# A change to a kernel

A Trainium2 kernel in raw Bass. Each change is traced through the code before it is run; then its result is given, and at the end why.

## The inputs

From the reference program:

~~~python
D_MODEL = 1024
BATCH = 1
SEQ = 2048
DEPTH = 1
DEC_BATCH = 8
DEC_SEQ = 8
PAST_LEN = 1024
PAGE_SIZE = 128
DILATED_GROUPS = ((128, 1), (512, 4), (2048, 16))
N_GROUPS = 3
HEADS_PER_GROUP = 4
HEAD_DIM_A = 64
N_HEADS_A = N_GROUPS * HEADS_PER_GROUP
WIDTH_A = N_HEADS_A * HEAD_DIM_A
STEPS_BACK = 128
A_BLOCK = 128
N_HEADS_B = 6
HEAD_DIM_B = 128
WIDTH_B = N_HEADS_B * HEAD_DIM_B
CONV_WIDTH = 4
CONV_DIM = 3 * WIDTH_B
GDN_CHUNK = 64
COL_QA = 0
COL_KA = COL_QA + WIDTH_A
COL_VA = COL_KA + WIDTH_A
COL_ZA = COL_VA + WIDTH_A
COL_QKVB = COL_ZA + WIDTH_A
COL_ZB = COL_QKVB + CONV_DIM
COL_AB = COL_ZB + WIDTH_B
COL_BB = COL_AB + N_HEADS_B
COL_GA = COL_BB + N_HEADS_B
COL_GB = COL_GA + D_MODEL
IN_WIDTH = COL_GB + D_MODEL
DEEPNORM_ALPHA = (2 * DEPTH) ** 0.25
DEEPNORM_BETA = (8 * DEPTH) ** -0.25
LN_EPS = 1e-5
RMS_EPS = 1e-6
kernel_name = 'dilated_swa_gated_deltanet_hybrid_step'
_drawn_inputs = setup_inputs
def setup_inputs(seed: int = 0) -> dict:
    key = jax.random.key(seed)
    ks = jax.random.split(key, 21)
    f32 = jnp.float32
    nrm = lambda k, shape, s: jax.random.normal(k, shape, f32) * s
    win_len = [min(w, PAST_LEN) for (w, _) in DILATED_GROUPS]
    win_shape = lambda L: (DEPTH, DEC_BATCH, L, 2, HEADS_PER_GROUP, HEAD_DIM_A)
    dt = jnp.exp(jax.random.uniform(ks[14], (DEPTH, N_HEADS_B), f32, np.log(1e-3), np.log(1e-1)))
    return {
        'x_prompt': nrm(ks[0], (BATCH, SEQ, D_MODEL), 1.0),
        'x_sample': nrm(ks[1], (DEC_BATCH, DEC_SEQ, D_MODEL), 1.0),
        'c_prompt': nrm(ks[2], (BATCH, D_MODEL), 1.0),
        'c_sample': nrm(ks[3], (DEC_BATCH, D_MODEL), 1.0),
        'cache_win1': nrm(ks[4], win_shape(win_len[0]), 1.0),
        'cache_win2': nrm(ks[5], win_shape(win_len[1]), 1.0),
        'cache_win3': nrm(ks[6], win_shape(win_len[2]), 1.0),
        'state_gdn': nrm(ks[7], (DEPTH, DEC_BATCH, N_HEADS_B, HEAD_DIM_B, HEAD_DIM_B), 0.2),
        'state_conv': nrm(ks[8], (DEPTH, DEC_BATCH, CONV_WIDTH - 1, CONV_DIM), 1.0),
        'w_ada': nrm(ks[9], (DEPTH, D_MODEL, 3 * D_MODEL), 0.5 * D_MODEL ** -0.5),
        'b_ada': nrm(ks[10], (DEPTH, 3 * D_MODEL), 0.01),
        'w_in': nrm(ks[11], (DEPTH, D_MODEL, IN_WIDTH), D_MODEL ** -0.5),
        'conv_w': nrm(ks[12], (DEPTH, CONV_WIDTH, CONV_DIM), CONV_WIDTH ** -0.5),
        'a_log': jnp.log(jax.random.uniform(ks[13], (DEPTH, N_HEADS_B), f32, 1.0, 16.0)),
        'dt_bias': dt + jnp.log(-jnp.expm1(-dt)),
        'gdn_norm': 1.0 + nrm(ks[15], (DEPTH, HEAD_DIM_B), 0.02),
        'w_out_a': nrm(ks[16], (DEPTH, WIDTH_A, D_MODEL), WIDTH_A ** -0.5),
        'w_out_b': nrm(ks[17], (DEPTH, WIDTH_B, D_MODEL), WIDTH_B ** -0.5),
        'w_o': nrm(ks[18], (DEPTH, D_MODEL, D_MODEL), DEEPNORM_BETA * D_MODEL ** -0.5),
        'ln_g': 1.0 + nrm(ks[19], (DEPTH, D_MODEL), 0.02),
        'ln_b': nrm(ks[20], (DEPTH, D_MODEL), 0.02),
    }
def setup_inputs(seed=0):
    import zlib
    import numpy as np
    out = dict(_drawn_inputs(seed))
    spreads = {}
    factors = {'cache_win1': 8.0,
     'cache_win2': 8.0,
     'cache_win3': 8.0,
     'gdn_norm': 8.0,
     'w_out_a': 4.192,
     'ln_g': 2.839,
     'ln_b': 2.949}
    for name, (base, spread) in spreads.items():
        noise = np.random.default_rng([zlib.crc32(name.encode()), seed]).standard_normal(out[name].shape)
        drawn = base * np.exp(spread * noise) if base else spread * noise
        out[name] = __import__('jax').numpy.asarray(drawn.astype(out[name].dtype))
    for name, factor in factors.items():
        out[name] = (out[name] * factor).astype(out[name].dtype)
    return out
~~~

## The kernel

This version passes the check below. Parts that the changes do not touch are left out, as marked.

~~~python
from contextlib import ExitStack
import numpy as np
import concourse.bass as bass
from concourse import mybir
F32 = mybir.dt.float32
F32R = mybir.dt.float32r
ALU = mybir.AluOpType
ACT = mybir.ActivationFunctionType
AX = mybir.AxisListType
P = 128
D = 1024
KT = D // P
SEQ = 2048
NSEQ, TS = 8, 8
SAMP = NSEQ * TS
# ... lines 16 to 18 left out
NG = len(GROUPS)
HPG, DH = 4, 64
# ... lines 21 to 28 left out
KEPT = tuple(len(p) for p in SEEN)
# ... lines 30 to 32 left out
NBLK = SEQ // P
# ... lines 34 to 55 left out
def modulate(nc, t, h_hi, h_lo):
    with ExitStack() as ctx:
        sb = lambda name, shape, dt=F32: ctx.enter_context(nc.sbuf_tensor(name, shape, dt))
# ... lines 59 to 112 left out
        def _(act):
            act.wait_ge(small_in, 48)
            act.activation(sc[:, :, :], c_sb[:, :, :], ACT.Silu).then_inc(silu_done, 1)
            for k in range(KT):
                act.wait_ge(h_step, 3 * k + 3)
                act.activation(h_hi[:, k, :], x_in[:, k % 2, :], ACT.Copy).then_inc(hi_done, 1)
# ... lines 119 to 141 left out
def project_features(nc, t, h_hi, h_lo):
    PAIRS = FT // 2
    seg, at = {}, 0
# ... lines 145 to 147 left out
    with ExitStack() as ctx:
        sb = lambda name, shape, dt=F32: ctx.enter_context(nc.sbuf_tensor(name, shape, dt))
# ... lines 150 to 168 left out
        first = lambda i: isinstance(i, int) and i == 0
        @block.sync
        def _(sp):
            def load(i, j, is_conv):
# ... lines 173 to 176 left out
                if is_conv:
# ... lines 178 to 180 left out
                    sp.dma_start(side[:, j, :], t["conv_side"][bass.ds(2 * i + j, 1)].rearrange("a p n -> p (a n)")
# ... lines 182 to 184 left out
            with sp.Fori(1, seg["conv"][1]) as i:
                for j in range(2):
                    load(i, j, True)
            with sp.Fori(seg["conv"][1], PAIRS) as i:
# ... lines 189 to 191 left out
        def _(pe):
            def pair(i):
                for j in range(2):
                    pe.wait_ge(lo_done[j], i + 1)
                    for c, (at, n) in enumerate(CHUNKS):
                        if not (first(i) and j == 0):
                            pe.wait_ge(bank_read[c], 2 * i + j)
                        for k in range(KT):
                            cols = slice(k * P, (k + 1) * P)
                            last = mm3(pe, ps[:, c, 0:n], (w_hi[:, j, cols], w_lo[:, j, cols]),
                                       (h_hi[:, k, at:at + n], h_lo[:, k, at:at + n]), k == 0, k == KT - 1)
                        last.then_inc(bank_full[c], 1)
            pair(0)
            with pe.Fori(1, PAIRS) as i:
                pair(i)
        @block.scalar
        def _(act):
            def split(i, j):
                act.wait_ge(raw_loaded[j], 16 * (i + 1))
                if not first(i):
                    act.wait_ge(bank_full[-1], 2 * i + j - 1)
                act.activation(w_hi[:, j, :], w_raw[:, j, :], ACT.Copy).then_inc(hi_done[j], 1)
            def empty(i, j, func, is_conv):
                if is_conv:
                    act.wait_ge(side_loaded[j], 16 * (i + 1))
                    if not first(i):
# ... lines 218 to 220 left out
                    act.activation(ext[:, :, 0:U_PRE], side[:, j, TAPS:].rearrange("p (s e) -> p s e", e=U_PRE),
                                   ACT.Copy).then_inc(state_put, 1)
                else:
                    act.wait_ge(stored[j], 16 * i)
                for c, (at, n) in enumerate(CHUNKS):
                    act.wait_ge(bank_full[c], 2 * i + j + 1)
                    if not is_conv:
                        last = act.activation(stage[:, j, at:at + n], ps[:, c, 0:n], func)
                    else:
                        m = min(n, SEQ - at)
                        last = act.activation(stage[:, j, U_PRE + at:U_PRE + at + m], ps[:, c, 0:m], func)
# ... lines 232 to 240 left out
            for j in range(2):
                empty(0, j, ACT.Copy, True), split(1, j), silu(0, j)
            with act.Fori(1, hi) as i:
                for j in range(2):
                    empty(i, j, ACT.Copy, True), split(i + 1, j), silu(i, j)
            for name, func in (("q", ACT.Copy), ("k", ACT.Copy), ("z", ACT.Silu)):
                with act.Fori(*seg[name]) as i:
                    for j in range(2):
                        empty(i, j, func, False), split(i + 1, j)
            with act.Fori(seg["g"][0], PAIRS - 1) as i:
# ... lines 251 to 255 left out
        def _(dve):
# ... lines 257 to 259 left out
            def convolve(i, j):
# ... lines 261 to 263 left out
                if not first(i):
# ... lines 265 to 283 left out
            with dve.Fori(1, seg["conv"][1]) as i:
                for j in range(2):
                    split(i + 1, j), convolve(i, j)
            with dve.Fori(seg["conv"][1] + 1, PAIRS) as i:
# ... lines 288 to 290 left out
        def _(pool):
            pool.memset(stage[:, :, 0:U_PRE], 0.0).then_inc(pad_zero, 1)
            def store(dst, i, j, base):
                for c in range(len(CHUNKS)):
                    pool.wait_ge(bank_read[c], 2 * i + j + 1)
                pool.dma_start(dst[bass.ds(2 * i + j - 2 * base, 1)].rearrange("a p n -> p (a n)"),
                               stage[:, j, 0:NT]).then_inc(stored[j], 16)
            def store_conv(i, j):
                for c in range(len(CHUNKS)):
                    pool.wait_ge(bank_read[c], 2 * i + j + 1)
                pool.dma_start(t["conv_tail"][bass.ds(2 * i + j, 1)].rearrange("a p n -> p (a n)"),
                               stage[:, j, U_SAMP - U_PRE:U_W]).then_inc(stored[j], 16)
                pool.wait_ge(conv_silu, 2 * i + j + 1)
                pool.dma_start(t["conv_d"][bass.ds(2 * i + j, 1)].rearrange("a p n -> p (a n)"),
                               conv[:, j, :]).then_inc(conv_stored[j], 16)
            with pool.Fori(*seg["conv"]) as i:
                for j in range(2):
                    store_conv(i, j)
            for name, dst in (("q", "q_d"), ("k", "k_T"), ("z", "z_d"), ("g", "g_d")):
                with pool.Fori(*seg[name]) as i:
                    for j in range(2):
                        store(t[dst], i, j, seg[name][0])
# ... lines 313 to 315 left out
def project_values(nc, t, h_hi, h_lo, ab):
    NB = NBLK + 1
    with ExitStack() as ctx:
        sb = lambda name, shape, dt=F32: ctx.enter_context(nc.sbuf_tensor(name, shape, dt))
# ... lines 320 to 338 left out
        def view(x, g, i, j):
            a, b, s = BLOCKS[g]
            if s == 1:
                return x[:, :, bass.ds(a * i + b * j, P)]
            if s == 4:
                return x[:, :, 512 * j:512 * (j + 1)].rearrange("p k (m s) -> p k m s", s=4)[:, :, :, bass.ds(i, 1)]
            return x[:, :, 0:SEQ].rearrange("p k (m s) -> p k m s", s=16)[:, :, :, bass.ds(4 * i + j, 1)]
        def rounds(eng, g, body):
            if g == 0:
                body(0)
            with eng.Fori(1 if g == 0 else 0, PASS) as i:
                body(i)
        zero = lambda u: isinstance(u, int) and u == 0
# ... lines 352 to 358 left out
        def _(pe):
            def tile(g, u, s, n):
                pe.wait_ge(hi_put[s], u + 1)
                pe.wait_ge(lo_put[s], u + 1)
                if not (isinstance(u, int) and u == 0):
# ... lines 364 to 376 left out
        def put(eng, copy, dst, src, done):
            for g in range(NG):
                def four(i):
                    for j in range(4):
                        s, u = j % 2, use(g, i, j)
                        if not zero(u):
                            eng.wait_ge(full[s], u)
                        v = view(src, g, i, j)
                        o = dst[:, s] if len(v.shape) == 3 else dst[:, s].unsqueeze(3)
                        copy(o, f32(v)).then_inc(done[s], 1)
                rounds(eng, g, four)
                eng.wait_ge(full[0], use(g, PASS, 0))
                copy(dst[:, 0, :, 0:SAMP], f32(src[:, :, SEQ:])).then_inc(done[0], 1)
                yield g
        @block.scalar
        def _(act):
            def split(g):
# ... lines 394 to 397 left out
                act.activation(wv_hi[:, :, :], wv_raw[:, :, :], ACT.Copy).then_inc(w_hi_done, 1)
            split(0)
            for g in put(act, lambda o, i: act.activation(o, i, ACT.Copy), x_hi, h_hi, hi_put):
# ... lines 401 to 403 left out
        def _(dve):
# ... lines 405 to 407 left out
            def empty(g, u, s, b, samples=False):
                dve.wait_ge(full[s], u + 1)
                rows = SAMP if samples else P
                if not (isinstance(u, int) and u == 0):
                    dve.wait_ge(stored[s], 16 * u)
                if g == 0:
                    dve.tensor_copy(ab[0:rows, bass.ds(b, 1), :], ps[0:rows, s, GW:VW].unsqueeze(1)).then_inc(ab_read[s], 1)
                dve.tensor_copy(v_out[0:rows, s, :], ps[0:rows, s, 0:GW]).then_inc(read[s], 1)
            def put_one(g, i, j):
# ... lines 417 to 420 left out
                o = x_lo[:, s] if len(v.shape) == 3 else x_lo[:, s].unsqueeze(3)
# ... lines 422 to 435 left out
        def _(pool):
            for g in range(NG):
                with pool.Fori(0, PASS) as i:
                    for j in range(4):
                        pool.wait_ge(read[j % 2], use(g, i, j) + 1)
                        pool.dma_start(t["v_out"][g, bass.ds(4 * i + j, 1)].rearrange("a p n -> p (a n)"),
                                       v_out[:, j % 2, :]).then_inc(stored[j % 2], 16)
                pool.wait_ge(read[0], use(g, PASS, 0) + 1)
                pool.dma_start(t["v_new"][g], v_out[0:SAMP, 0, :]).then_inc(stored[0], 16)
            for j in range(2):
                pool.wait_ge(stored[j], 16 * base(NG, j))
NSTAT = 2 * HPG
PAIR = 2 * DH
NP_ = HPG // 2
NPT = NG * NP_
MASKED = -1.0e30
def attend_prompt(nc, t):
    with ExitStack() as ctx:
        sb = lambda name, shape, dt=F32: ctx.enter_context(nc.sbuf_tensor(name, shape, dt))
        pb = lambda name, shape: ctx.enter_context(nc.psum_tensor(name, shape, F32))
        sem = t["sem"]
        q_sb = sb("q_sb", [P, NG, NP_, SEQ])
        k_sb = sb("k_sb", [P, NG, NP_, SEQ])
# ... lines 459 to 467 stand in the diff
        turnstile = sb("turnstile", [P, NP_])
        rows = sb("rows", [P, NBLK, GW])
        stats = sb("stats", [P, NG, NBLK, NSTAT])
        ps_s = [pb(f"ps_s{p}", [P, 2, 2 * P]) for p in range(NP_)]
        ps_t = [pb(f"ps_t{p}", [P, 4, P]) for p in range(NP_)]
        ps_o = pb("ps_o", [P, HPG, DH])
        const_in, zeroed = sem("const_in"), sem("q_zeroed")
        qk_in = [sem(f"qk_in{g}") for g in range(NG)]
        v_in = [sem(f"v_in{g}") for g in range(NG)]
        stat_put = sem("stat_put")
        q_put, neg_put, o_full, o_read = sem("q_put"), sem("neg_put"), sem("o_full"), sem("o_read")
        s_full = [sem(f"s_full{p}") for p in range(NP_)]
        s_read = [sem(f"s_read{p}") for p in range(NP_)]
        exp_done = [sem(f"exp_done{p}") for p in range(NP_)]
        t_full = [sem(f"t_full{p}") for p in range(NP_)]
        t_read = [sem(f"t_read{p}") for p in range(NP_)]
        row_stored = [sem(f"row_stored{g}") for g in range(NG)]
# ... lines 485 to 525 stand in the diff
                sp.dma_start(q_sb[:, g], t["q_d"][2 * g:2 * g + 2, :, 0:SEQ].rearrange("a p n -> p a n")).then_inc(qk_in[g], 16)
                sp.dma_start(v_sb[:, g], t["v_out"][g, 0:NBLK].rearrange("b p n -> p b n")).then_inc(v_in[g], 16)
                sp.dma_start(k_sb[:, g], t["k_T"][2 * g:2 * g + 2, :, 0:SEQ].rearrange("a p n -> p a n")).then_inc(qk_in[g], 16)
                if g == 0:
                    sp.dma_start(bias[:, :, :, :], t["bias_prompt"]).then_inc(const_in, 16)
                    sp.dma_start(ident[:, :], t["ident"]).then_inc(const_in, 16)
            def store(x):
# ... lines 533 to 546 stand in the diff
            for g, (_, s) in enumerate(GROUPS):
                st = t["stats_d"][:, g, :]
                if g == 0:
                    pairs = [(st.rearrange("(b p) n -> p b n", p=P), stats[:, g])]
                elif g == 1:
                    pairs = [(st[512 * j:512 * (j + 1)].rearrange("(m s) n -> m s n", s=s), stats[:, g, j::4]) for j in range(4)]
                else:
                    pairs = [(st.rearrange("(m s) n -> m s n", s=s), stats[:, g])]
                for dst, src in pairs:
                    sp.dma_start(dst, src).then_inc(stats_stored, 16)
            sp.wait_ge(stats_stored, 16 * 6)
            for g in range(NG):
# ... lines 559 to 601 stand in the diff
                    for h in range(2):
                        head = 2 * p + h
                        for b in range(x.kb):
                            v = v_sb[:, x.g, bass.ds(x.b - (x.kb - 1) + b, 1), DH * head:DH * (head + 1)]
# ... lines 606 to 615 stand in the diff
                src, dst = ps_t[p][:, 0:4:2, :], probs_T[:, p, 0:4:2, :]
            copy(dst, src).then_inc(t_read[p], 1)
        @block.vector
        def _(dve):
            dve.wait_ge(const_in, 32)
# ... lines 621 to 627 stand in the diff
                    for h in range(2):
                        head = 2 * p + h
                        off = 2 * P - P * x.kb
                        dve.tensor_tensor_reduce(out=scores[:, p, h, 0:P * x.kb], in0=ps_s[p][:, h, 0:P * x.kb],
                                                 in1=bias[:, x.g, head, off:], scale=DH ** -0.5, scalar=-3.0e38, op0=ALU.add,
                                                 op1=ALU.max, accum_out=top[:, head:head + 1]).then_inc(s_read[p], 1)
                for p in range(NP_):
                    dve.wait_ge(s_read[p], 2 * (x.u + 1))
                dve.tensor_scalar(neg[:, :], top[:, :], -1.0, None, ALU.mult).then_inc(neg_put, 1)
# ... lines 637 to 663 stand in the diff
QR = HPG * TS
NEWC = NG * SAMP
BANKS = [P + NEWC, KEPT[1]] + [512] * (KEPT[2] // 512)
KEYS = sum(BANKS)
def attend_samples(nc, t):
    with ExitStack() as ctx:
        sb = lambda name, shape, dt=F32: ctx.enter_context(nc.sbuf_tensor(name, shape, dt))
        pb = lambda name, shape: ctx.enter_context(nc.psum_tensor(name, shape, F32))
        sem = t["sem"]
        kc = sb("kc", [P, NSEQ, NP_, CACHED])
        vc = sb("vc", [P, NSEQ, KT_C, GW])
        q_in = sb("q_s", [P, NPT, SAMP])
        k_new = sb("k_new", [P, NPT, SAMP])
        v_new = sb("v_new", [SAMP, NG, GW])
        bias = sb("bias_s", [P, 2, KEYS])
        ident = sb("ident_s", [P, P])
        q_bd = sb("q_bd_s", [P, NPT, NSEQ, HPG, TS])
        probs = sb("probs_s", [P, KEYS])
# ... lines 682 to 687 left out
        att = sb("att_s", [P, NPT, SAMP])
        ps_s = [pb(f"ps_ss{b}", [P, 512]) for b in range(len(BANKS))]
        ps_t = [pb(f"ps_st{b}", [P, 4, P]) for b in range(2)]
        ps_o = [pb(f"ps_so{b}", [P, NPT, HALF, 2 * TS]) for b in range(2)]
        small_in, zeroed, q_put = sem("small_in_s"), sem("zeroed_s"), sem("q_put_s")
        k_in = [sem(f"kc_in{r}") for r in range(NSEQ)]
        v_in = [sem(f"vc_in{r}") for r in range(NSEQ)]
        scored, attended, maxed, softened = sem("scored"), sem("attended"), sem("maxed"), sem("softened")
        chain, neg_done = sem("chain_s"), sem("neg_done_s")
        exped, t_full, t_read, att_put, att_out = sem("exped"), sem("t_full_s"), sem("t_read_s"), sem("att_put"), sem("att_out")
# ... lines 698 to 702 left out
        def _(sp):
# ... lines 704 to 707 left out
            sp.dma_start(ident[:, :], t["ident"]).then_inc(small_in, 16)
            for a in range(2):
                for s in range(HALF * a, HALF * (a + 1)):
                    sp.dma_start(kc[:, s], t["k_cache"][s]).then_inc(k_in[s], 16)
                for s in range(HALF * a, HALF * (a + 1)):
                    sp.dma_start(vc[:, s], t["v_cache"][s]).then_inc(v_in[s], 16)
            sp.wait_ge(att_put, 4)
            sp.dma_start(t["att_s"], att[:, :, :]).then_inc(att_out, 16)
            sp.wait_ge(att_out, 16)
        @block.gpsimd
        def _(pool):
            pool.memset(q_bd[:, :, :, :, :], 0.0).then_inc(zeroed, 1)
            pool.wait_ge(zeroed, 1)
            pool.wait_ge(small_in, 80)
            for p in range(NP_):
                for h in range(2):
                    half = slice(DH * h, DH * (h + 1))
                    for g in range(NG):
                        pool.tensor_scalar(q_bd[half, NP_ * g + p, :, 2 * p + h, :],
                                           q_in[half, NP_ * g + p, :].rearrange("p (s e) -> p s e", e=TS),
                                           DH ** -0.5, None, ALU.mult).then_inc(q_put, 1)
        @block.tensor
        def _(pe):
            pe.wait_ge(q_put, 4 * NG)
            def score(s):
                pe.wait_ge(k_in[s], 16)
                out = slice(QR * (s % HALF), QR * (s % HALF + 1))
                def add(dst, g, keys):
                    for p in range(NP_):
                        last = pe.matmul(dst, q_bd[:, NP_ * g + p, s].rearrange("p h e -> p (h e)"), keys(p),
                                         start=p == 0, stop=p == NP_ - 1, tile_position=(0, QR * (s % HALF)))
                    return last
                add(ps_s[0][out, 0:P], 0, lambda p: kc[:, s, p, 0:P])
                for g in range(NG):
                    add(ps_s[0][out, P + SAMP * g:P + SAMP * (g + 1)], g, lambda p: k_new[:, NP_ * g + p, :])
                at = P
                for n in range(1, len(BANKS)):
                    last = add(ps_s[n][out, :], min(n, 2), lambda p: kc[:, s, p, at:at + 512])
                    at += 512
                last.then_inc(scored, 1)
            def turn(a):
                pe.wait_ge(softened, a + 1)
                for r, tiles in enumerate(ROUNDS):
                    u = len(ROUNDS) * a + r
                    if u >= 2:
                        pe.wait_ge(t_read, u - 1)
                    if tiles == "new":
                        for g in range(NG):
                            last = pe.transpose(ps_t[u % 2][0:SAMP, g, :], probs[:, P + SAMP * g:P + SAMP * (g + 1)], ident[:, :])
                    else:
                        for n, k in enumerate(tiles):
                            last = pe.transpose(ps_t[u % 2][:, n, :], probs[:, col[k]:col[k] + P], ident[:, :])
                    last.then_inc(t_full, 1)
            def weigh(s):
                pe.wait_ge(v_in[s], 16)
                pe.wait_ge(t_read, len(ROUNDS) * (s // HALF + 1))
                for g in range(NG):
                    for p in range(NP_):
                        dst = ps_o[s // HALF][:, NP_ * g + p, s % HALF, :]
                        rows = slice(QR * (s % HALF) + 2 * TS * p, QR * (s % HALF) + 2 * TS * (p + 1))
                        feats = slice(PAIR * p, PAIR * (p + 1))
                        for k in range(tile0[g], tile0[g + 1]):
                            pe.matmul(dst, vc[:, s, k, feats], probs_T[:, k, rows], start=k == tile0[g], stop=False)
                        last = pe.matmul(dst, v_new[:, g, feats], new_T[:, g, rows], start=False, stop=True)
                last.then_inc(attended, 1)
            for a in range(2):
                if a:
                    pe.wait_ge(maxed, 1)
                for s in range(HALF):
                    score(HALF * a + s)
                turn(a)
                for s in range(HALF):
                    weigh(HALF * a + s)
        @block.vector
        def _(dve):
# ... lines 783 to 787 left out
            for a in range(2):
                dve.wait_ge(small_in, 80)
                dve.wait_ge(scored, HALF * (a + 1))
                if a:
                    dve.wait_ge(t_full, len(ROUNDS))
                at = 0
                for b, w in enumerate(BANKS):
                    ins = dve.tensor_tensor_reduce(out=probs[:, at:at + w], in0=ps_s[b][:, 0:w], in1=bias[:, a, at:at + w],
                                                   scale=1.0, scalar=-3.0e38, op0=ALU.add, op1=ALU.max,
                                                   accum_out=top[:, b:b + 1])
                    at += w
# ... lines 799 to 805 left out
                dve.tensor_scalar(probs[:, :], probs[:, :], rden[:, :], None, ALU.mult).then_inc(softened, 1)
                for r, tiles in enumerate(ROUNDS):
                    dve.wait_ge(t_full, len(ROUNDS) * a + r + 1)
                    if a and r == 0:
                        dve.wait_ge(attended, HALF)
                    src = ps_t[(len(ROUNDS) * a + r) % 2]
# ... lines 812 to 817 left out
                for h in range(2):
                    half = slice(DH * h, DH * (h + 1))
                    dve.tensor_copy(att[half, :, SAMP // 2 * a:SAMP // 2 * (a + 1)].rearrange("p a (s e) -> p a s e", e=TS),
                                    ps_o[a][half, :, :, TS * h:TS * (h + 1)]).then_inc(att_put, 1)
        @block.scalar
        def _(act):
            for a in range(2):
# ... lines 825 to 827 left out
                act.activation(probs[:, :], probs[:, :], ACT.Exp, bias=neg[:, :], accum_out=den[:, :]).then_inc(exped, 1)
# ... lines 829 to 832 left out
class Steps:
    def __init__(self, sem, names):
        self.sem, self.names, self.n = sem, names, 0
# ... lines 836 to 839 left out
    def wait(self, eng, name, i=0):
        eng.wait_ge(self.sem, len(self.names) * i + self.names.index(name) + 1)
    def wait_back(self, eng, name, i):
        if not (isinstance(i, int) and i < 2):
            eng.wait_ge(self.sem, len(self.names) * i + self.names.index(name) + 1 - 2 * len(self.names))
    def wait_last(self, eng, name, i):
        if not (isinstance(i, int) and i == 0):
            eng.wait_ge(self.sem, len(self.names) * i + self.names.index(name) + 1 - len(self.names))
# ... lines 848 to 854 left out
def heads(x):
    return x.unsqueeze(1).broadcast_to([x.shape[0], NHB] + list(x.shape[1:]))
def decay_coefficients(nc, t, ab, coef):
    NB = NBLK + 1
    with ExitStack() as ctx:
        sb = lambda name, shape, dt=F32: ctx.enter_context(nc.sbuf_tensor(name, shape, dt))
# ... lines 861 to 871 left out
        over = lambda s: s.unsqueeze(1).broadcast_to([P, NB, NHB])
# ... lines 873 to 879 left out
        def _(dve):
# ... lines 881 to 896 left out
            for rows, bl, at in pairs:
                w = (bl.stop - bl.start) * NHB
                G = ps[rows, 0, at:at + w].rearrange("p (b h) -> p b h", h=NHB)
                last = ps[rows, 1, at:at + w].rearrange("p (b h) -> p b h", h=NHB)
# ... lines 901 to 908 left out
        def _(act):
# ... lines 910 to 916 left out
            link(act.activation(y[:, :, :], y[:, :, :], ACT.Exp))
            link(act.activation(y[:, :, :], y[:, :, :], ACT.Ln, bias=1.0))
            act.wait_ge(loaded, 64)
            link(act.activation(a_log[:, :], a_log[:, :], ACT.Exp))
            act.wait_ge(v, 11)
            link(act.activation(c["eG"][:, 0:NBLK], c["G"][:, 0:NBLK], ACT.Exp))
            link(act.activation(c["eG"][0:SAMP, NBLK:], c["G"][0:SAMP, NBLK:], ACT.Exp))
            two = coef[:, 0:NBLK, 3:5, :].rearrange("p b c h -> p b (c h)")
            link(act.activation(two, two, ACT.Exp))
            two = coef[0:SAMP, NBLK:, 3:5, :].rearrange("p b c h -> p b (c h)")
            link(act.activation(two, two, ACT.Exp))
        @block.tensor
        def _(pe):
            pe.wait_ge(v, 5)
            pe.wait_ge(loaded, 64)
            for n, m in enumerate((tri, same)):
                pe.matmul(ps[:, n, 0:NBLK * NHB].rearrange("p (b h) -> p b h", h=NHB), m[:, 0, :], c["g"][:, 0:NBLK],
                          start=True, stop=True)
                last = pe.matmul(ps[0:SAMP, n, NBLK * NHB:NB * NHB].unsqueeze(1), m[0:SAMP, 1, 0:SAMP],
                                 c["g"][0:SAMP, NBLK:], start=True, stop=True)
            last.then_inc(summed, 1)
def delta_prompt(nc, t, coef):
    NP2 = NBLK // 2
    with ExitStack() as ctx:
        sb = lambda name, shape, dt=F32: ctx.enter_context(nc.sbuf_tensor(name, shape, dt))
        pb = lambda name, shape: ctx.enter_context(nc.psum_tensor(name, shape, F32))
# ... lines 943 to 945 left out
        ident, ones, tri = sb("ident_d", [P, P]), sb("ones_d", [P, P]), sb("tri_d", [P, P])
# ... lines 947 to 962 left out
        S = sb("S", HW)
# ... lines 964 to 966 left out
        loaded, zeroed = sem("d_const"), sem("d_zeroed")
# ... lines 968 to 1000 left out
        def _(sp):
            for dst, name in ((ident, "ident"), (ones, "ones"), (tri, "tri"), (upper_big, "upper_big"),
                              (level0, "level0"), (level0_T, "level0_T")):
                sp.dma_start(dst[:, :], t[name]).then_inc(loaded, 16)
# ... lines 1005 to 1024 left out
        def _(pool):
            for y in Y[:-1]:
                for j in range(2):
                    pool.memset(y[j][:, :, :], 0.0).then_inc(zeroed, 1)
            pool.memset(S[:, :, :], 0.0).then_inc(zeroed, 1)
            def store(p):
# ... lines 1031 to 1059 left out
        def _(pe):
            pe.wait_ge(loaded, 16 * 7)
            pe.wait_ge(zeroed, 2 * len(Y) - 1)
# ... lines 1063 to 1147 left out
        def _(dve):
            dve.wait_ge(loaded, 16 * 7)
            dve.wait_ge(zeroed, 2 * len(Y) - 1)
# ... lines 1151 to 1255 left out
        def _(act):
            def turn(j, dst, name, src, p):
                pe1[j].wait(act, src, p)
                for z in range(2):
                    last = act.activation(dst[:, H3[z], :], ps[j][z][:, 0:3, :], ACT.Copy)
                ac1[j].done(last, name)
# ... lines 1262 to 1299 left out
def delta_samples(nc, t, coef):
    with ExitStack() as ctx:
        sb = lambda name, shape, dt=F32: ctx.enter_context(nc.sbuf_tensor(name, shape, dt))
        pb = lambda name, shape: ctx.enter_context(nc.psum_tensor(name, shape, F32))
        sem = t["sem"]
        R = SAMP
        ident, ones = sb("ident_e", [P, P]), sb("ones_e", [P, P])
# ... lines 1307 to 1339 left out
        def _(sp):
            for dst, src in ((ident, "ident"), (ones, "ones"), (limit, "limit"), (level0, "level0"), (level0_T, "level0_T")):
                sp.dma_start(dst[:, :], t[src]).then_inc(loaded, 16)
            for dst, src in ((tri, "tri_incl"), (levels, "levels"), (of_seq, "of_seq")):
                sp.dma_start(dst[:, :, :], t[src]).then_inc(loaded, 16)
# ... lines 1345 to 1440 left out
            def do(ins, name):
                dv.done(ins, name)
                dv.wait(dve, name)
# ... lines 1444 to 1522 left out
KA = WA // P
# ... lines 1524 to 1526 left out
def split_weights(act, src, tiles, w_raw, w_hi, wr_in, w_hi_done, w_lo_done):
# ... lines 1528 to 1531 left out
    for k in range(tiles):
# ... lines 1533 to 1537 left out
        act.activation(w_hi[:, k, :], w_raw[:, k % RAW, :], ACT.Copy).then_inc(w_hi_done, 1)
def merge_branches(nc, t):
    with ExitStack() as ctx:
        sb = lambda name, shape, dt=F32: ctx.enter_context(nc.sbuf_tensor(name, shape, dt))
        pb = lambda name, shape: ctx.enter_context(nc.psum_tensor(name, shape, F32))
# ... lines 1543 to 1546 left out
        ident, norm = sb("ident_f", [P, P]), sb("norm_f", [P, 1])
# ... lines 1548 to 1558 left out
        ps_t = [pb(f"ps_ft{b}", [P, 4, P]) for b in range(3)]
# ... lines 1560 to 1565 left out
        d_steps = Steps(sem("f_dve"), ["least", "diff", "wd", "total", "rtotal", "share", "att", "ss", "eps", "rs", "o"]
                        + [f"g{b}" for b in range(3)] + ["split"])
        a_steps = Steps(sem("f_act"), ["share", "squares", "root", "hi"])
        p_steps = Steps(sem("f_pe"), [f"turn{b}" for b in range(3)])
# ... lines 1570 to 1575 left out
        def flow(eng, part, mult):
            def step(nxt, now):
                for f in range(NF):
                    if f // 4 < len(blocks(nxt[0])):
                        part(*nxt, f // 4, f % 4)
                    mult(*now, f)
# ... lines 1582 to 1594 left out
        def _(sp):
            sp.dma_start(ident[:, :], t["ident"]).then_inc(const_in, 16)
# ... lines 1597 to 1652 left out
        def _(dve):
# ... lines 1654 to 1656 left out
            def part(n, j, k, q):
                b, m = blocks(n)[k], rows_of(n)
                rows, stat = rows2[:, k], stat2[:, k]
                def do(ins, name):
                    d_steps.done(ins, name)
                    d_steps.wait(dve, name, b)
                if q == 0:
# ... lines 1664 to 1671 left out
                    att = rows[0:m, 0:KA, :].rearrange("p a n -> p (a n)").rearrange("p (g d) -> p g d", d=DH)
# ... lines 1673 to 1683 left out
                elif q == 2:
                    dve.wait_ge(z_in, 16 * (b + 1))
                    for r in range(3):
                        p_steps.wait(dve, f"turn{r}", b)
# ... lines 1688 to 1698 left out
                else:
                    a_steps.wait(dve, "hi", b)
                    at = slice(P * k, P * k + m)
# ... lines 1702 to 1747 left out
def finish(nc, t):
    with ExitStack() as ctx:
        sb = lambda name, shape, dt=F32: ctx.enter_context(nc.sbuf_tensor(name, shape, dt))
        pb = lambda name, shape: ctx.enter_context(nc.psum_tensor(name, shape, F32))
# ... lines 1752 to 1798 left out
        def _(act):
            split_weights(act, t["w_o"], KT, w_raw, w_hi, wr_in, w_hi_done, w_lo_done)
            def split(i, j, m=P):
# ... lines 1802 to 1804 left out
                act.activation(m_hi[:, j, :, 0:m], m_raw[:, j, :, 0:m], ACT.Copy).then_inc(hi_done[j], 1)
# ... lines 1806 to 1836 left out
                def do(ins, name):
                    d_steps.done(ins, name)
                    d_steps.wait(dve, name, b)
# ... lines 1840 to 1914 left out
def tables():
# ... lines 1916 to 1925 left out
    at = [0, P + NEWC, P + NEWC + KEPT[1]]
# ... lines 1927 to 1957 left out
        sb = lambda name, shape, dt=F32: ctx.enter_context(nc.sbuf_tensor(name, shape, dt))
# ... lines 1959 to 2027 left out
~~~

## The check

Each version is built for the chip and then run in the instruction-level simulator with its race detector on. The run must end, and the outputs must be finite and agree with the reference within bounds. A version can fail by a data race, a semaphore race, a deadlock, NaN or inf, wrong values, a read of memory that it has not written, or a refusal by the build. The simulator fills memory that was never written with NaN and refuses most reads of bytes that still belong to an earlier tile.

## Change 1, to the kernel above

~~~diff
--- before.py
+++ after.py
@@ -459,9 +459,9 @@
         v_sb = sb("v_sb", [P, NG, NBLK, GW])
         bias = sb("bias_p", [P, NG, HPG, 2 * P])
         ident = sb("ident_a", [P, P])
-        q_bd = sb("q_bd", [P, NP_, 2, P])
+        q_bd = sb("q_bd", [P, 2, NP_, 2, P])
         scores = sb("scores", [P, NP_, 2, 2 * P])
-        probs = sb("probs", [P, NP_, 2, 2 * P])
+        probs = sb("probs", [P, 2, NP_, 2, 2 * P])
         probs_T = sb("probs_T", [P, NP_, 4, P])
         top = sb("top", [P, HPG])
         neg = sb("neg", [P, HPG])
@@ -485,41 +485,53 @@
         stats_stored = sem("stats_stored")
         block = ctx.enter_context(nc.Block(name="attend_prompt"))
         class Unit:
-            def __init__(self, g, i, j=0):
+            def __init__(self, g, i, j):
                 self.g, self.i, self.j = g, i, j
-                self.b = 4 * i + j if g == 1 else i
+                self.b = 4 * i + j
                 self.u = g * NBLK + self.b
-                self.first = g == 0 and isinstance(i, int) and i == 0
-                self.kb = 1 if g == 2 or (g == 1 and j == 0) or self.first else 2
+                self.slot = j % 2
+                self.kb = 1 if g == 2 or (g == 1 and j == 0) or not self.after(1) else 2
+            def after(self, n):
+                return not (isinstance(self.u, int) and self.u < n)
             def tokens(self, x, back):
                 if self.g == 0:
-                    return x[..., bass.ds(P * (self.i - back), P * (1 + back))]
+                    return x[..., bass.ds(P * (self.b - back), P * (1 + back))]
                 if self.g == 1:
                     part = x[..., 512 * (self.j - back):512 * (self.j + 1)]
                     return part.rearrange(self.pat(x, 4), s=4)[..., bass.ds(self.i, 1)]
-                return x.rearrange(self.pat(x, 16), s=16)[..., bass.ds(self.i, 1)]
+                return x.rearrange(self.pat(x, 16), s=16)[..., bass.ds(self.b, 1)]
             def pat(self, x, s):
                 lead = " ".join("abcd"[:len(x.shape) - 1])
                 return f"{lead} (m s) -> {lead} m s"
-        def schedule(eng, ahead, behind, enter=lambda g: None):
-            step = lambda nxt, now: (ahead(nxt), behind(now))
-            ahead(Unit(0, 0))
-            enter(0)
-            step(Unit(0, 1), Unit(0, 0))
-            with eng.Fori(1, NBLK - 1) as i:
-                step(Unit(0, i + 1), Unit(0, i))
-            step(Unit(1, 0, 0), Unit(0, NBLK - 1))
-            enter(1)
-            with eng.Fori(0, 3) as i:
-                for j in range(4):
-                    step(Unit(1, i, j + 1) if j < 3 else Unit(1, i + 1, 0), Unit(1, i, j))
-            for j in range(4):
-                step(Unit(1, 3, j + 1) if j < 3 else Unit(2, 0), Unit(1, 3, j))
-            enter(2)
-            with eng.Fori(0, NBLK - 1) as i:
-                step(Unit(2, i + 1), Unit(2, i))
-            behind(Unit(2, NBLK - 1))
-        nothing = lambda x: None
+        def schedule(eng, step, enter=lambda g: None):
+            def at(g, k):
+                if k < 0:
+                    return at(g - 1, NBLK - 1) if g else None
+                if k >= NBLK:
+                    return at(g + 1, 0) if g + 1 < NG else None
+                return Unit(g, k // 4, k % 4)
+            step(at(0, 0), None, None)
+            step(at(0, 1), at(0, 0), None)
+            for g in range(NG):
+                enter(g)
+                straight = 4 if g == 0 else 0
+                for k in range(1, straight + 1):
+                    step(at(g, k + 1), at(g, k), at(g, k - 1))
+                with eng.Fori(straight // 4, 3) as i:
+                    line = [Unit(g, i, j) for j in range(4)] + [Unit(g, i + 1, j) for j in range(2)]
+                    for k in range(1, 5):
+                        step(line[k + 1], line[k], line[k - 1])
+                for k in range(NBLK - 3, NBLK + 1):
+                    step(at(g, k + 1), at(g, k), at(g, k - 1))
+        def in_order(eng, do, enter=lambda g: None):
+            for g in range(NG):
+                enter(g)
+                if g == 0:
+                    for j in range(4):
+                        do(Unit(0, 0, j))
+                with eng.Fori(1 if g == 0 else 0, 4) as i:
+                    for j in range(4):
+                        do(Unit(g, i, j))
         @block.sync
         def _(sp):
             for g in range(NG):
@@ -533,14 +545,14 @@
                 sp.wait_ge(o_read, x.u + 1)
                 att = t["att_d"][:, x.g, :]
                 if x.g == 0:
-                    dst = att[bass.ds(P * x.i, P)]
+                    dst = att[bass.ds(P * x.b, P)]
                 elif x.g == 1:
                     dst = att[512 * x.j:512 * (x.j + 1)].rearrange("(m s) n -> m s n", s=4)[:, bass.ds(x.i, 1)]
                 else:
-                    dst = att.rearrange("(m s) n -> m s n", s=16)[:, bass.ds(x.i, 1)]
+                    dst = att.rearrange("(m s) n -> m s n", s=16)[:, bass.ds(x.b, 1)]
                 src = rows[:, bass.ds(x.b, 1), :]
                 sp.dma_start(dst, src if x.g else src.rearrange("p a n -> p (a n)")).then_inc(row_stored[x.g], 16)
-            schedule(sp, nothing, store)
+            in_order(sp, store)
             sp.wait_ge(stat_put, NG * NBLK)
             for p in range(NP_):
                 sp.wait_ge(exp_done[p], 2 * NG * NBLK)
@@ -559,43 +571,42 @@
                 sp.wait_ge(row_stored[g], 16 * NBLK)
         @block.gpsimd
         def _(pool):
-            pool.memset(q_bd[:, :, :, :], 0.0).then_inc(zeroed, 1)
+            pool.memset(q_bd[:, :, :, :, :], 0.0).then_inc(zeroed, 1)
             pool.wait_ge(zeroed, 1)
             def put(x):
-                if x.g == 0 and isinstance(x.i, int) or (x.g and isinstance(x.i, int) and x.i == 0 and x.j == 0):
-                    pool.wait_ge(qk_in[x.g], 32)
-                if not x.first:
+                if x.after(2):
                     for p in range(NP_):
-                        pool.wait_ge(s_full[p], x.u)
+                        pool.wait_ge(s_full[p], x.u - 1)
                 for h in range(2):
                     half = slice(DH * h, DH * (h + 1))
                     src = x.tokens(q_sb[half, x.g], 0)
-                    dst = q_bd[half, :, h, :]
+                    dst = q_bd[half, x.slot, :, h, :]
                     pool.tensor_copy(dst if x.g == 0 else dst.unsqueeze(3), src).then_inc(q_put, 1)
-            schedule(pool, put, nothing)
+            in_order(pool, put, lambda g: pool.wait_ge(qk_in[g], 32))
         @block.tensor
         def _(pe):
             pe.wait_ge(const_in, 32)
             def score(x):
                 pe.wait_ge(q_put, 2 * (x.u + 1))
                 for p in range(NP_):
-                    if not x.first:
+                    if x.after(1):
                         pe.wait_ge(s_read[p], 2 * x.u)
                     k = x.tokens(k_sb[:, x.g, p], x.kb - 1)
                     for h in range(2):
                         out = ps_s[p][:, h, 0:P * x.kb]
-                        last = pe.matmul(out if x.g == 0 else out.unsqueeze(2), q_bd[:, p, h, :], k, start=True, stop=True)
+                        last = pe.matmul(out if x.g == 0 else out.unsqueeze(2), q_bd[:, x.slot, p, h, :], k, start=True, stop=True)
                     last.then_inc(s_full[p], 1)
-            def combine(x):
+            def transpose(x):
                 for p in range(NP_):
                     pe.wait_ge(exp_done[p], 2 * (x.u + 1))
-                    if not x.first:
+                    if x.after(1):
                         pe.wait_ge(t_read[p], x.u)
                     for h in range(2):
                         for b in range(x.kb):
-                            last = pe.transpose(ps_t[p][:, 2 * h + b, :], probs[:, p, h, b * P:(b + 1) * P], ident[:, :])
+                            last = pe.transpose(ps_t[p][:, 2 * h + b, :], probs[:, x.slot, p, h, b * P:(b + 1) * P], ident[:, :])
                     last.then_inc(t_full[p], 1)
-                if not x.first:
+            def weigh(x):
+                if x.after(1):
                     pe.wait_ge(o_read, x.u)
                 for p in range(NP_):
                     pe.wait_ge(t_read[p], x.u + 1)
@@ -606,10 +617,17 @@
                             last = pe.matmul(ps_o[:, head, :].unsqueeze(1), probs_T[:, p, 2 * h + b, :], v,
                                              start=b == 0, stop=b == x.kb - 1)
                 last.then_inc(o_full, 1)
-            schedule(pe, score, combine, lambda g: pe.wait_ge(v_in[g], 16))
+            def step(nxt, now, prev):
+                if nxt:
+                    score(nxt)
+                if prev:
+                    weigh(prev)
+                if now:
+                    transpose(now)
+            schedule(pe, step, lambda g: pe.wait_ge(v_in[g], 16))
         def turn(eng, copy, p, x):
             eng.wait_ge(t_full[p], x.u + 1)
-            if not x.first:
+            if x.after(1):
                 eng.wait_ge(o_full, x.u)
             src, dst = ps_t[p][:, :, :], probs_T[:, p, :, :]
             if x.kb == 1:
@@ -621,7 +639,7 @@
             def maxima(x):
                 for p in range(NP_):
                     dve.wait_ge(s_full[p], x.u + 1)
-                    if not x.first:
+                    if x.after(1):
                         dve.wait_ge(exp_done[p], 2 * x.u)
                         dve.wait_ge(stat_put, x.u)
                     dve.memset(turnstile[:, p:p + 1], 0.0)
@@ -637,27 +655,38 @@
                 dve.tensor_scalar(stats[:, x.g, bass.ds(x.b, 1), 0:HPG], top[:, :].unsqueeze(1), -1.0, None,
                                   ALU.mult).then_inc(stat_put, 1)
             def results(x):
-                turn(dve, lambda o, i: dve.tensor_copy(o, i), 0, x)
                 dve.wait_ge(o_full, x.u + 1)
                 dve.tensor_copy(rows[:, bass.ds(x.b, 1), 0:GW], ps_o[:, :, :].rearrange("p h d -> p (h d)").unsqueeze(1)
                                 ).then_inc(o_read, 1)
+            def step(nxt, now, prev):
+                if prev:
+                    turn(dve, lambda o, i: dve.tensor_copy(o, i), 0, prev)
+                if nxt:
+                    maxima(nxt)
+                if prev:
+                    results(prev)
             def enter(g):
                 if g:
                     dve.wait_ge(row_stored[g - 1], 16 * NBLK)
-            schedule(dve, maxima, results, enter)
+            schedule(dve, step, enter)
         @block.scalar
         def _(act):
             def exps(x):
                 act.wait_ge(neg_put, x.u + 1)
                 for p in range(NP_):
-                    if not x.first:
-                        act.wait_ge(t_full[p], x.u)
+                    if x.after(2):
+                        act.wait_ge(t_full[p], x.u - 1)
                     for h in range(2):
                         head = 2 * p + h
-                        act.activation(probs[:, p, h, 0:P * x.kb], scores[:, p, h, 0:P * x.kb], ACT.Exp,
+                        act.activation(probs[:, x.slot, p, h, 0:P * x.kb], scores[:, p, h, 0:P * x.kb], ACT.Exp,
                                        bias=neg[:, head:head + 1],
                                        accum_out=stats[:, x.g, bass.ds(x.b, 1), HPG + head]).then_inc(exp_done[p], 1)
-            schedule(act, exps, lambda x: turn(act, lambda o, i: act.activation(o, i, ACT.Copy), 1, x))
+            def step(nxt, now, prev):
+                if prev:
+                    turn(act, lambda o, i: act.activation(o, i, ACT.Copy), 1, prev)
+                if nxt:
+                    exps(nxt)
+            schedule(act, step)
 CACHED = sum(KEPT)
 KT_C = CACHED // P
 HALF = NSEQ // 2
~~~

### Trace

1. The diff in order.
- `q_bd` and `probs` gain a leading slot axis of 2.
- `Unit` now always takes `j`; `b = 4*i + j`, `slot = j % 2`, and `first` becomes `after(n)`.
- `schedule` passes three units (nxt, now, prev) through an inner `at(g, k)`; `in_order` is new, for sync and Pool.
- Sync: `store` indexes by `x.b`.
- Pool: 5-D memset; `put` waits `s_full >= u - 1` from u = 2 and writes `q_bd[half, x.slot]`; the `qk_in` wait moves into `enter`.
- PE: `combine` splits into `transpose` and `weigh`; order is score(nxt), weigh(prev), transpose(now).
- DVE: turn(prev), maxima(nxt), results(prev).
- ACT: turn(prev), exps(nxt); `exps` waits `t_full >= u - 1` and writes `probs[:, x.slot]`.

2. Space. Visible tensors per partition: q_sb, k_sb, v_sb 49152 each = 147456; bias 12288; ident 512; q_bd 4096; scores 4096; probs 8192; probs_T 4096; rows 16384; stats 1536; small ones 40. The sum is 198696 bytes against about 212992 usable. Growth is 6144. Tensors held by the caller are left out, but about 14 KB remain.

3. First trips. Does the order hang at the start? PE: score(0); score(1), transpose(0); score(2), weigh(0), transpose(1). DVE: maxima(0); maxima(1); turn(0), maxima(2), results(0). ACT: exps(0); exps(1); turn(0), exps(2). score(1) needs `s_read >= 2`, from maxima(0). transpose(0) needs `exp_done >= 2`, from exps(0). turn(0) needs `t_full >= 1`. weigh(0) needs `t_read >= 1` from turn(0), which precedes maxima(2) on DVE. transpose(1) needs `exp_done >= 4` from exps(1), already ahead of turn(0) on ACT. turn(1) needs `o_full >= 1` from weigh(0). Every wait points backwards, so the start runs.

4. Slot reuse in `probs`. exps(2) writes slot 0 after `t_full[p] >= 1`, which transpose(0) raises once its reads of slot 0 are done. `probs_T[p]` is rewritten by turn(x) after `o_full >= x.u`, thus after weigh(x-1). `ps_t` is rewritten by transpose(x) after `t_read >= x.u`. For units that come once each in order, these hold.

5. Slot reuse in `q_bd`. put(2) writes slot 0 after `s_full >= 1`, so after score(0). put(3) waits 2 and writes slot 1. Sound, provided the k-th increment of `s_full` really belongs to unit k-1.

6. Middle trips in group 0. `straight = 4`: now = 1, 2, 3, 4. Then Fori(1, 3): i = 1 gives now 5..8, i = 2 gives now 9..12. `line` holds 4i..4i+5, so k = 4 takes nxt = line[5] = 4i+5, now = 4i+4, prev = 4i+3. Contiguous. The closing loop is `range(NBLK - 3, NBLK + 1)`: k = 13, 14, 15, 16.

7. Group edge. What does `at` return there?
- k = 13: nxt at(0,14), now 13, prev 12.
- k = 14: nxt 15, now 14, prev 13.
- k = 15: nxt = at(0, 16). The line `return at(g + 1, 0) if g + 1 < NG else None` gives unit (1,0), u = 16.
- k = 16: nxt = at(0, 17). The same line again gives (1, 0), because it passes the constant 0 rather than the excess over NBLK. Now = at(0,16) = u 16, prev = 15.
Group 1 then starts at k = 1 with nxt = at(1, 2), u = 18. So nxt runs ..., 15, 16, 16, 18: u = 16 comes twice, u = 17 never. The edge from group 1 to 2 repeats u = 32 and skips 33 in the same way. At the end of group 2, at(2,16) and at(2,17) are both None, which is right.

8. What does the second score(16) wait for? `q_put >= 34` is met already by the first call's condition. `pe.wait_ge(s_read[p], 2 * x.u)` asks for 32, which maxima(15) supplied. Nothing asks for 34, the value after the first maxima(16). Between the two scores PE runs weigh(14) (`o_read >= 14`, `t_read >= 15`) and transpose(15) (`exp_done >= 32`, `t_read >= 15`). Those follow from results(13), turn(14) and exps(15). On DVE the first maxima(16) comes after turn(14), so none of these values proves that it has read `ps_s`. The second score(16) therefore writes `ps_s[p]` with no order against the first `tensor_tensor_reduce` over `in0=ps_s[p]`. This is one PSUM bank, written by TensorE and read by VectorE; the Trainium skill's PSUM page says the hardware does not arbitrate and raises PSUM_COLLISION for it.

9. The DVE side. The second maxima(16) waits `s_full >= 17`, met by the first score, so it too may read `ps_s` while the second score writes. It waits `exp_done >= 32`, met by exps(15), and then overwrites `scores`, which the first exps(16) on ACT may still be reading. Same for `neg`. `stat_put >= 16` adds nothing.

10. Pool side. put(18) waits `s_full >= 17`, met by the first score(16), then writes `q_bd` slot 0. The second score(16) reads slot 0. That is another unordered pair, and it breaks the proviso of step 5.

11. Does it hang instead? Each engine still makes 48 calls of nxt, because one repeat replaces one missing unit, so `s_full`, `s_read`, `neg_put`, `stat_put` and `exp_done` keep their totals. At k = 16, turn(15) needs `t_full >= 16` from transpose(15) and `o_full >= 15` from weigh(14), both earlier on PE. transpose(16) needs `exp_done >= 34`, given by the first exps(16). Unit 18 needs 36 in `s_read`, given by the 18th maxima. No cycle appears.

12. Values. transpose(17) reads `probs` slot 1, last written by exps(15), so attention for unit 17 would use block 15's probabilities, and `stats` for b = 1 of group 1 is never written, although sync later stores `stats[:, g]`. Those follow later than step 8.

13. Remaining places. `store` with `in_order` covers 16 units per group, and `row_stored` reaches 16 * NBLK. DVE `enter(1)` waits `row_stored[0]` after results(15) has been issued at k = 16, so it is satisfiable. `qk_in` is waited by Pool before the first put of the group, and PE's score follows through `q_put`.

14. Weighing. The repeated unit at the group edge leaves `ps_s`, `scores` and `q_bd` accesses unordered whatever the timing, and the race detector meets them at u = 16, before the unwritten stats are stored or the outputs compared. The wrong values and the unwritten read rank behind. The forecast is a data race.

Verdict before the run: it fails with a data race (chance of passing: 2 in 100).

### Result

The version failed with a data race.

~~~text
RaceCondition: Single-core race (core 0)
READ(q_bd) without proper synchronization with prior op WRITE(q_bd) which is Pool instruction #170, but this READ is only synchronized with Pool instructions through #167.
Prior Instruction I-3272 :  PL TensorCopy out=[dt.float32@q_bd_set:[[1024, 64], [256, 2], [1, 128]]] in=[dt.float32@q_sb_set:R[Pool_tmp_3277][[12288, 64], [2048, 2], [4, 128]]]  update:S[q_put]++1
Current Instruction I-3946 :  PE Matmult wait:S[s_read0]>=32 out=[dt.float32@ps_s0_set:[[512, 128], [1, 128]]] in=[dt.float32@k_sb_set+4096:[[12288, 128], [4, 128]], dt.float32@q_bd_set:[[1024, 128], [1, 128]]] start_tensor_calc=True stop_tensor_calc=True tile_size=(128, 128) tile_position=(0, 0) 
~~~

## Trying a fix

Step 10 found this: the Pool write #170 fits `put(18)`, and the PE read of `q_bd` slot 0, waiting `s_read0>=32`, is the second `score(16)`, synchronized only through #167. Step 7 names the line. The repair must carry the excess `k - NBLK`, making the units 16, 17, 18.

~~~diff
--- before.py
+++ after.py
@@ -509,5 +509,5 @@
                     return at(g - 1, NBLK - 1) if g else None
                 if k >= NBLK:
-                    return at(g + 1, 0) if g + 1 < NG else None
+                    return at(g + 1, k - NBLK) if g + 1 < NG else None
                 return Unit(g, k // 4, k % 4)
             step(at(0, 0), None, None)
~~~

At `k = 16`, `nxt` becomes `(g + 1, 1)`, while `now` stays `(g + 1, 0)`. Units 17 and 33 are scored once, so 48 units arrive in order and every slot wait counts the right predecessor. `at(2, 16)` and `at(2, 17)` stay None, and the branch for negative `k` is never reached. Totals and space do not change. The remaining risk is a fault in groups 1 or 2 that the race hid; the waits, followed around both edges, show neither a cycle nor an early reuse. Chance of passing: 92 in 100.

The patched version passed the check.

The run confirms the cure: the patched version passed the check, though it was not run on a chip. The patch adds no wait and gives up nothing: both slots and the look-ahead of two units remain. The pass does not test `return at(g - 1, NBLK - 1) if g else None`, which drops its offset likewise. No call passes a negative `k`, so mending it would change nothing now.

## Why change 1 failed

The deciding rule is the code's own count: each semaphore total must stand for one unit on all the engines, as `pool.wait_ge(s_full[p], x.u - 1)` assumes. Before the change `schedule` wrote each group edge out by hand, and Pool and PE walked that same list.

On a chip the results would be wrong too (not run). Whatever the timing, unit 17 gets no scores, so its transpose takes stale `probs` and its `stats` stay unwritten. The Trainium skill's PSUM page adds that a TensorE write beside a VectorE read in one bank is not arbitrated.

The trace in hindsight. Steps 7 and 10 decided it, and both hold on recount: 48 calls in all, with 16 and 32 doubled and 17 and 33 missing. Step 8 put `ps_s` in front; the checker named `q_bd` first. Step 2's 198696 bytes recount correctly; its headroom rests on left-out caller tensors, and the version did build. The `ps_s`, `scores` and `neg` overlaps of steps 8 and 9, and the stale `probs` and missing `stats` of step 12, have the same cause; the patched version has none of them.

To carry over. When a software pipeline is made to look two units ahead, list the unit numbers it yields across each group edge and check that every one occurs exactly once, in the same order as on the engines that walk the units by another loop.
